# A change to a kernel

A Trainium2 kernel in Tile for eight cores. Each change is traced through the code before it is run; then its result is given, and at the end why.

## The inputs

From the reference program:

~~~python
D_MODEL = 1024
BATCH = 1
SEQ = 2048
DEPTH = 1
N_META = 16
D_MIX = D_MODEL
CONV_WIDTH = D_MIX // 4
HG_WIDTH = D_MIX // 2
HG_HEAD_DIM = 128
HG_HEADS = HG_WIDTH // HG_HEAD_DIM
POOL_WIDTH = D_MIX - CONV_WIDTH - HG_WIDTH
POOL_WINDOWS = (2, 4, 8, 16)
POOL_GROUPS = len(POOL_WINDOWS)
POOL_GROUP_DIM = POOL_WIDTH // POOL_GROUPS
SHORT_CONV_K = 3
FFN_CONV_K = 3
D_FF = 2816
CHUNK = 64
D_IN = 3 * CONV_WIDTH + 4 * HG_WIDTH + POOL_WIDTH
ALPHA = (2 * DEPTH) ** 0.25
BETA = (8 * DEPTH) ** -0.25
LN_EPS = 1e-5
RMS_EPS = 1e-6
F_FLOOR = 1e-30
SPLIT_SIZES = (CONV_WIDTH,) * 3 + (HG_WIDTH,) * 4 + (POOL_WIDTH,)
SPLIT_IDX = tuple(int(s) for s in np.cumsum(SPLIT_SIZES)[:-1])
kernel_name = "hymba_conv_hgrn2_pool_deepnorm"
_first_inputs = setup_float32
_narrow_inputs = setup_float32
~~~

The reference program's inputs, by name, type and shape, before any split over the cores:

~~~text
x: bfloat16 [1, 2048, 1024]
meta_tokens: bfloat16 [16, 1024]
hg_lower_bounds: bfloat16 [1, 512]
w_in: bfloat16 [1, 1024, 3072]
w_conv: bfloat16 [1, 256, 3]
w_pool: bfloat16 [1, 4, 64, 64]
pool_scale: bfloat16 [1, 256]
hg_norm_g: bfloat16 [1, 128]
w_o: bfloat16 [1, 1024, 1024]
ln1_g: bfloat16 [1, 1024]
ln1_b: bfloat16 [1, 1024]
w_up: bfloat16 [1, 1024, 5632]
w_ffn_conv: bfloat16 [1, 5632, 3]
b_ffn_conv: bfloat16 [1, 5632]
w_down: bfloat16 [1, 2816, 1024]
ln2_g: bfloat16 [1, 1024]
ln2_b: bfloat16 [1, 1024]
~~~

## The kernel

This version passes the check below. Parts that the changes do not touch are left out, as marked.

~~~python
import numpy as np
import ml_dtypes
import concourse.bass as bass
import concourse.tile as tile
from concourse import mybir
F32 = mybir.dt.float32
BF = mybir.dt.bfloat16
U8 = mybir.dt.uint8
ALU = mybir.AluOpType
ACTF = mybir.ActivationFunctionType
P = 128
HALO = 18
NT = 274
NY = 258
ALPHA = 2.0 ** 0.25
LN_EPS = 1e-5
RMS_EPS = 1e-6
F_FLOOR = 1e-30
WCOLS = 80
def input_shard_spec():
    return {}
def _core_table():
# ... lines 23 to 41 left out
    return t
def _masks():
    s = np.arange(P)[:, None]
    t = np.arange(P)[None, :]
    ms = [(s // 4 == t // 4) & (s <= t), (s // 16 == t // 16) & (s // 4 < t // 4), s // 16 < t // 16]
    m = np.stack(ms, 1).astype(np.uint8)
    return np.repeat(m[:, :, None, :], 4, axis=2)
def _consts():
    c = np.zeros((P, 4, P), np.float32)
    c[:, 0] = np.eye(P)
    c[:, 1] = 1.0
    c[:, 2] = np.eye(P) * ALPHA
    c[:, 3] = 1.0 / 1024
    return c.astype(ml_dtypes.bfloat16)
def _rev(ap):
    dims = [list(d) for d in ap.ap]
    st, n = dims[-1]
    dims[-1] = [-st, n]
    return bass.AP(tensor=ap.tensor, offset=ap.offset + st * (n - 1), ap=dims)
def kernel(tc, ins, outs):
    nc = tc.nc
    out = outs[0]
    PSUM = bass.MemoryType.PSUM
    with (
        nc.allow_low_precision("bf16 compute"),
        tc.tile_pool(name="cst", bufs=1) as cst,
        tc.tile_pool(name="big", bufs=1) as big,
        tc.tile_pool(name="work", bufs=2) as work,
        tc.tile_pool(name="psum", bufs=8, space=PSUM) as psum,
    ):
        def ps(name):
            return psum.tile([P, 512], F32, tag="ps", name=name)
# ... lines 74 to 77 left out
        OFF_B, OFF_C, OFF_D = 49152, 98304, 114688
        x2 = ins["x"][0]
        ct = cst.tile([P, WCOLS], F32, name="ct")
        cb16 = cst.tile([P, 4, P], BF, name="cb16")
        msk = cst.tile([P, 3, 512], U8, name="msk")
        xm = [big.tile([P, 1024], BF, offset=OFF_D + 2048 * i, name=f"xm{i}") for i in range(2)]
        xh = big.tile([HALO, 1024], BF, offset=OFF_D + 4096, name="xh")
        mh = big.tile([16, 1024], BF, offset=OFF_D + 6144, name="mh")
        w_in = ins["w_in"][0].rearrange("(k p) n -> p k n", p=P)
        cols = dict(f=(1280, 512), i=(1792, 512), q=(768, 512), g=(2304, 512),
                    p=(2816, 256), c=(0, 768))
        W = {}
        off = 0
        for nm, (c0, n) in cols.items():
            W[nm] = big.tile([P, 8, n], BF, offset=off, name=f"win_{nm}")
            off += 16 * n
        vecs = cst.tile([63, P], BF, name="vecs")
        fct = cst.tile([46, 384], BF, name="fct")
# ... lines 96 to 100 left out
        nc.sync.dma_start(ct[:], core_d[bass.ds(pid, 1)].rearrange("o p w -> p (o w)"))
        def load_w(nm, k0=0, k1=8):
            c0, n = cols[nm]
            nc.sync.dma_start(W[nm][:, k0:k1, :], w_in[:, k0:k1, c0:c0 + n])
# ... lines 105 to 115 left out
        nc.sync.dma_start(fct[44:46, :], ins["w_conv"][0].rearrange("(j p) t -> j (p t)", p=P))
        load_w("g")
        load_w("p")
        wpb = cst.tile([P, 2, P], BF, name="wpb")
        nc.gpsimd.memset(wpb[:], 0.0)
        ident = cb16[:, 0, :]
        ones = cb16[:, 1, :]
        aident = cb16[:, 2, :]
        mean = cb16[:, 3, :]
        dg = cst.tile([HALO, 36], BF, name="dg")
        nc.vector.tensor_copy(dg[:], ct[0:HALO, 32:68])
        hbig = cst.tile([P, 16], BF, name="hbig")
        nc.vector.tensor_scalar(hbig[:], ct[:, 0:16], -8192.0, 8192.0, ALU.mult, ALU.add)
        zero = cst.tile([P, 1], F32, name="zero")
        nc.vector.memset(zero[:], 0.0)
        epsr = cst.tile([P, 2], F32, name="epsr")
        nc.vector.memset(epsr[:, 0:1], RMS_EPS)
        nc.vector.memset(epsr[:, 1:2], LN_EPS)
        def region(start, end):
            at = [start]
            def alloc(name, shape, dtype):
                n = int(np.prod(shape[1:])) * mybir.dt.size(dtype)
                t = big.tile(shape, dtype, offset=at[0], name=name)
                at[0] += (n + 63) // 64 * 64
                assert at[0] <= end, (name, at[0] - end)
                return t
            return alloc
        dt = region(OFF_D + 8192, OFF_D + 61952)
        late = region(OFF_D, OFF_D + 8192)
        bt = region(OFF_B + 4 * 8192, OFF_C)
        NB = 288
        fg = bt("fg", [P, 4, NB], F32)
        R = bt("R", [P, 4, 272], F32)
# ... lines 149 to 151 left out
        KB = [[dt(f"K{i}", [P, 4, NB], BF) for i in range(4)]]
        KB.append([KB[0][3]] + [dt(f"K4_{i}", [P, 4, NB], BF) for i in range(1, 4)])
        K64 = dt("K64", [P, 4, NB], BF)
        KB.append([KB[1][3], KB[0][1], KB[0][2], K64])
        Q, Q4, Q16, Q64 = [dt(nm, [P, 4, NB], BF) for nm in ("Q", "Q4", "Q16", "Q64")]
# ... lines 157 to 161 left out
        D128 = dt("D128", [P, 4, 2], F32)
        itok = [dt(f"it{c}", [P if c < 2 else 32, 512], BF) for c in range(3)]
        kdT = [dt(f"kdT{c}", [P if c < 2 else 16, 4, P], BF) for c in range(3)]
        ssend = dt("ssend", [P, 520], BF)
        srecv = dt("srecv", [P, 8, 520], BF)
        CH = [(0, 128), (128, 128), (256, 32)]
# ... lines 168 to 177 left out
        def table_set(name, after):
            t = nc.scalar.preload_act_table_set(name)
            for a in after:
                tc.add_manual_dep(t.ins, a.ins.name, nosync, reason="table set follows the last user of the one before")
            return t
        def behind(inst, t):
            tc.add_manual_dep(inst.ins, t.ins.name, nosync, reason="uses the table set")
            return inst
        xT = cst.tile([P, 8, NT], BF, name="xT")
        for T in range(2):
            pt = psum.tile([P, 8, P], BF, tag="ps", name="pt")
            for k in range(8):
                nc.tensor.transpose(pt[:, k, :], xm[T][:, k * P:(k + 1) * P], ident)
            c0 = HALO + T * P
            nc.vector.tensor_copy(xT[:, 0:4, c0:c0 + P], pt[:, 0:4, :])
            nc.scalar.copy(xT[:, 4:8, c0:c0 + P], pt[:, 4:8, :])
# ... lines 194 to 199 left out
        A = [late("A0", [P, 4, NT], BF), late("A1", [P, 4, P + HALO], BF), late("A2", [32, 4, 32], BF)]
        for a in A:
            nc.gpsimd.memset(a[:], 0.0)
        def inproj(w, m):
            t = ps("pin")
            for k in range(8):
                nc.tensor.matmul(t[:, 0:NT], W[w][:, k, m * P:(m + 1) * P], xT[:, k, :], start=(k == 0), stop=(k == 7))
            return t
        K0 = KB[0][0]
        sigs = []
        tf = [ps(f"pf{h}") for h in range(4)]
        for k0 in (0, 4):
            for h in range(4):
# ... lines 213 to 224 left out
        t_silu = table_set("silu_and_others", sigs)
# ... lines 226 to 228 left out
        for c, (c0, n) in enumerate(CH):
# ... lines 230 to 234 left out
        for c in range(3):
            t = psum.tile([P, 4, P], BF, tag="ps", name="ptk")
# ... lines 237 to 246 left out
        with tc.collective(replica_groups=[list(range(8))], shared_outs=[srecv[:]], sems=1) as cc:
            (sem,) = cc.sems
            inc = cc.remote_dma_broadcast_einops(srecv[:], ssend[:], remote_sem=sem, repeat="R p f -> S p R f")
            cc.wait_inc(sem, inc, acquire=[srecv[:]])
            trig = cc.last_trigger
        def later(inst):
            tc.add_manual_dep(inst.ins, trig.ins.name, mybir.DependencyInfo(mybir.DependencyClass.Sync, mybir.DependencyReason.DATA), reason="weights queue behind the exchange")
        c0, n = cols["c"]
        later(nc.sync.dma_start(W["c"][:], w_in[:, :, c0:c0 + n]))
        for g in range(4):
            h = (g % 2) * 64
            later(nc.sync.dma_start(wpb[h:h + 64, g // 2, h:h + 64], ins["w_pool"][0, g]))
        wo = big.tile([P, 8, 1024], BF, offset=OFF_C, name="wo")
        later(nc.sync.dma_start(wo[:], ins["w_o"][0].rearrange("(k p) n -> p k n", p=P)))
        w_up = ins["w_up"][0].rearrange("(k p) (g n) -> p k g n", p=P, g=2)
        WU = {}
        def load_up(c, o):
            WU[c] = big.tile([P, 8, 2, 256], BF, offset=o, name=f"wup{c}")
            for g in range(2):
                later(nc.sync.dma_start(WU[c][:, :, g, :], w_up[:, :, g, 256 * c:256 * c + 256]))
        for c in range(4):
            load_up(c, OFF_B + 8192 * c)
        l2g = cst.tile([P, 1024], BF, name="l2g")
        l2b = cst.tile([P, 1024], BF, name="l2b")
# ... lines 271 to 282 left out
        def ksteps(lev, u, nblk, dec):
            for j in (1, 2, 3):
                s = KB[lev][j - 1]
                d = KB[lev][j]
                if u < 16:
                    sv = s[:].rearrange("p h (n b) -> p (h n) b", b=4 * u)
                    dv = d[:].rearrange("p h (n b) -> p (h n) b", b=4 * u)
                    D_ = dec[:, :, j:j + 1].to_broadcast([P, nblk, j * u])
                    nc.vector.tensor_mul(dv[:, :, 0:j * u], sv[:, :, 0:j * u], D_)
                    nc.scalar.copy(dv[:, :, j * u:j * u + u], KB[lev][0][:].rearrange("p h (n b) -> p (h n) b", b=4 * u)[:, :, j * u:j * u + u])
                else:
                    sv = s[:, :, 0:256].rearrange("p h (n b) -> p h n b", b=4 * u)
                    dv = d[:, :, 0:256].rearrange("p h (n b) -> p h n b", b=4 * u)
                    D_ = dec[:, :, :, j:j + 1].to_broadcast([P, 4, 4, j * u])
                    nc.vector.tensor_mul(dv[:, :, :, 0:j * u], sv[:, :, :, 0:j * u], D_)
                    nc.gpsimd.tensor_copy(dv[:, :, :, j * u:j * u + u], KB[lev][0][:, :, 0:256].rearrange("p h (n b) -> p h n b", b=4 * u)[:, :, :, j * u:j * u + u])
# ... lines 299 to 305 left out
        D16v = D16[:, :, 0:16].rearrange("p h (n b) -> p h n b", b=4)
# ... lines 307 to 310 left out
        D64v = D64[:].rearrange("p h (c two) -> p h c two", two=2)
        nc.vector.tensor_mul(D128[:].unsqueeze(3), D64v[:, :, :, 0:1], D64v[:, :, :, 1:2])
        def evac(lev, c, t, b, t0):
            n = CH[c][1]
            def v(x):
                x = x[:, :, 0:n]
                return x[:, :, t0:n] if b >= n else x.rearrange("p h (m b) -> p h m b", b=b)[:, :, :, t0:b]
            m = msk[0:n, lev, :].rearrange("p (h t) -> p h t", h=4)
            t = t[0:n, 0:4 * n].rearrange("p (h t) -> p h t", h=4)
            nc.vector.copy_predicated(v(A[c][:]), v(m), v(t))
        vt = cst.tile([P, 4, 64], F32, name="vt")
        for c, (c0, n) in enumerate(CH):
            t = ps("pA")
# ... lines 324 to 329 left out
        pv_ = psum.tile([P, 4, 64], BF, tag="ps", name="pv_")
# ... lines 331 to 335 left out
        fcb, l1g, l1b, psc, gno = vt[:, 0, 0:44], vt[:, 0, 44:52], vt[:, 0, 52:60], vt[:, 0, 60:62], vt[:, 0, 62:63]
        def fcw(jj, tp):
            return vt[:, 1 + tp, jj:jj + 1]
        def wcv(m, tp):
            return vt[:, 1 + tp, 44 + m:45 + m]
        Q4v = Q4[:].rearrange("p h (n b) -> p (h n) b", b=16)
        Q16v = Q16[:].rearrange("p h (n b) -> p (h n) b", b=16)
        nc.gpsimd.tensor_copy(Q16v[:, :, 0:4], Q4v[:, :, 0:4])
        nc.vector.tensor_mul(Q16v[:, :, 4:16].rearrange("p n (j b) -> p n j b", b=4), Q4v[:, :, 4:16].rearrange("p n (j b) -> p n j b", b=4),
                             E16[:].unsqueeze(3).to_broadcast([P, 72, 3, 4]))
        gs = late("gs", [P, 4, NY], BF)
        for c, (c0, n) in enumerate(CH):
            t = ps("pA")
            for h in range(4):
                for j in (1, 2, 3):
                    o_ = t[0:n, h * n:(h + 1) * n].rearrange("p (m b) -> p m b", b=16)[:, :, 4 * j:4 * j + 4]
                    r_ = Q4[:, h, c0:c0 + n].rearrange("p (m b) -> p m b", b=16)[:, :, 4 * j:4 * j + 4]
                    nc.tensor.matmul(o_, KB[1][j - 1][:, h, c0:c0 + n], r_, start=True, stop=True)
            evac(1, c, t, 16, 4)
        silus = []
        for h in range(4):
            t = inproj("g", h)
            silus.append(behind(nc.scalar.activation(gs[:, h, :], t[:, 16:NT], ACTF.Silu), t_silu))
        t_ln = table_set("natural_log_exp_and_others", silus)
        pd = []
        for m in range(2):
            t = inproj("p", m)
            v = work.tile([P, NT], F32, name="pv", tag="w", bufs=10)
            nc.scalar.copy(v[:], t[:, 0:NT])
            s = work.tile([P, NT], F32, name="pl_s", tag="w", bufs=10)
            s2 = work.tile([P, NT], F32, name="pl_s2", tag="w", bufs=10)
            nc.gpsimd.tensor_add(s[:, 1:NT], v[:, 1:NT], v[:, 0:NT - 1])
            if m == 0:
                nc.gpsimd.tensor_add(s2[64:128, 3:NT], s[64:128, 3:NT], s[64:128, 1:NT - 2])
                nc.gpsimd.tensor_copy(s2[0:64, 3:NT], s[0:64, 3:NT])
                fin = s2
            else:
                nc.gpsimd.tensor_add(s2[:, 3:NT], s[:, 3:NT], s[:, 1:NT - 2])
                s8 = work.tile([P, NT], F32, name="pl_s8", tag="w", bufs=10)
                nc.gpsimd.tensor_add(s8[:, 7:NT], s2[:, 7:NT], s2[:, 3:NT - 4])
                s16 = work.tile([P, NT], F32, name="pl_s16", tag="w", bufs=10)
                nc.gpsimd.tensor_add(s16[64:128, 16:NT], s8[64:128, 16:NT], s8[64:128, 8:NT - 8])
                nc.gpsimd.tensor_copy(s16[0:64, 16:NT], s8[0:64, 16:NT])
                fin = s16
            d = work.tile([P, NY], BF, name="pl_d", tag="wb", bufs=5)
            nc.vector.scalar_tensor_tensor(d[:], fin[:, 16:NT], ct[:, 70 + m:71 + m], v[:, 16:NT], ALU.mult, ALU.subtract)
            nc.vector.scalar_tensor_tensor(d[:, 0:1], fin[:, 16:17], ct[:, 68 + m:69 + m], v[:, 16:17], ALU.mult, ALU.subtract)
            pd.append(d)
        ksteps(2, 16, 16, D16v)
        nc.gpsimd.tensor_copy(Q64[:, :, 0:256].rearrange("p h (n b) -> p h n b", b=64)[:, :, :, 0:16],
                              Q16[:, :, 0:256].rearrange("p h (n b) -> p h n b", b=64)[:, :, :, 0:16])
        nc.gpsimd.tensor_copy(Q64[:, :, 256:272], Q16[:, :, 256:272])
        for j in (1, 2, 3):
            o_ = Q64[:, :, 0:256].rearrange("p h (n b) -> p h n b", b=64)[:, :, :, 16 * j:16 * j + 16]
            r_ = Q16[:, :, 0:256].rearrange("p h (n b) -> p h n b", b=64)[:, :, :, 16 * j:16 * j + 16]
            nc.vector.tensor_mul(o_, r_, E64[:, :, :, j - 1:j].to_broadcast([P, 4, 4, 16]))
        nc.vector.tensor_mul(Q64[:, :, 272:288], Q16[:, :, 272:288], D16[:, :, 16:17].to_broadcast([P, 4, 16]))
        t = ps("pAc")
        for h in range(4):
            nc.tensor.matmul(t[0:32, h * 32 + 16:h * 32 + 32], KB[2][0][:, h, 256:288], Q16[:, h, 272:288], start=True, stop=True)
        evac(2, 2, t, 128, 16)
        for c in range(2):
            c0 = 128 * c
            t = ps("pA")
            for h in range(4):
                for j in (1, 2, 3):
                    o_ = t[:, h * 128:(h + 1) * 128].rearrange("p (m b) -> p m b", b=64)[:, :, 16 * j:16 * j + 16]
                    r_ = Q16[:, h, c0:c0 + 128].rearrange("p (m b) -> p m b", b=64)[:, :, 16 * j:16 * j + 16]
                    nc.tensor.matmul(o_, KB[2][j - 1][:, h, c0:c0 + 128], r_, start=True, stop=True)
                nc.tensor.matmul(t[:, h * 128 + 64:h * 128 + 80], KB[2][0][:, h, c0:c0 + 128], Q16[:, h, c0 + 64:c0 + 80], start=True, stop=True)
            for h in range(4):
                nc.tensor.matmul(t[0:64, h * 128 + 64:h * 128 + 128], K64[:, h, c0:c0 + 64], Q64[:, h, c0 + 64:c0 + 128], start=True, stop=True, skip_group_check=True)
            evac(2, c, t, 128, 16)
        K64v = K64[:, :, 0:256].rearrange("p h (n b) -> p h n b", b=128)
        Q64v = Q64[:, :, 0:256].rearrange("p h (n b) -> p h n b", b=128)
        nc.vector.tensor_mul(K64v[:, :, :, 0:64], K64v[:, :, :, 0:64], D64v[:, :, :, 1:2].to_broadcast([P, 4, 2, 64]))
        nc.vector.tensor_mul(Q64v[:, :, :, 64:128], Q64v[:, :, :, 64:128], D64v[:, :, :, 0:1].to_broadcast([P, 4, 2, 64]))
        QC = dt("QC", [P, 4, HALO], BF)
        nc.vector.tensor_mul(QC[:], Q64[:, :, 256:NT], D128[:, :, 1:2].to_broadcast([P, 4, HALO]))
        t = ps("pAB")
        tv = t[:].rearrange("p (h t) -> p h t", h=4)
        for h in range(4):
            nc.tensor.matmul(tv[:, h, :], K64[:, h, 0:128], Q64[:, h, 128:256], start=True, stop=True)
        nc.scalar.copy(A[0][:, :, 128:256], tv)
        t = ps("pAC")
        tv = t[:, 0:8 * HALO].rearrange("p (c h t) -> p c h t", c=2, h=4)
        for h in range(4):
            nc.tensor.matmul(tv[:, 0, h, :], K64[:, h, 0:128], QC[:, h, :], start=True, stop=True)
            nc.tensor.matmul(tv[:, 1, h, :], K64[:, h, 128:256], Q64[:, h, 256:NT], start=True, stop=True)
        nc.scalar.copy(A[0][:, :, 256:NT], tv[:, 0])
        nc.scalar.copy(A[1][:, :, 128:146], tv[:, 1])
        nc.vector.tensor_mul(Q64[:, :, 128:256], Q64[:, :, 128:256], D128[:, :, 0:1].to_broadcast([P, 4, 128]))
        nc.vector.tensor_mul(QC[:], QC[:], D128[:, :, 0:1].to_broadcast([P, 4, HALO]))
        wgt = late("wgt", [P, 4, 8], F32)
        dall = late("dall", [P, 4, 8], F32)
        rd = srecv[:, :, 512:520].bitcast(F32).rearrange("p r h -> p h r")
        mk = ct[:, 16:24].unsqueeze(1).to_broadcast([P, 4, 8])
        imk = ct[:, 24:32].unsqueeze(1).to_broadcast([P, 4, 8])
        nc.vector.tensor_mul(dall[:], rd, mk)
        nc.vector.tensor_add(dall[:], dall[:], imk)
        nc.vector.memset(wgt[:, :, 7:8], 1.0)
        for j in range(6, -1, -1):
            nc.vector.tensor_mul(wgt[:, :, j:j + 1], wgt[:, :, j + 1:j + 2], dall[:, :, j + 1:j + 2])
        nc.vector.tensor_mul(wgt[:], wgt[:], mk)
        Sin = late("Sin", [P, 512], BF)
        dgm = dt("dgm", [P, 4, 7, P], BF)
        for h in range(4):
            for j in range(7):
                w_ = wgt[:, h, j:j + 1]
                if h < 2:
                    nc.vector.tensor_scalar(dgm[:, h, j, :], ident, w_, None, ALU.mult)
                elif h == 2:
                    nc.scalar.mul(dgm[:, h, j, :], ident, w_)
                else:
                    nc.gpsimd.tensor_scalar(dgm[:, h, j, :], ident, w_, None, ALU.mult)
        to = [ps(f"po{h}") for h in range(4)]
        for h in range(4):
            t = to[h]
            hs = slice(128 * h, 128 * h + 128)
            nc.tensor.matmul(t[:, 0:NT], itok[0][:, hs], A[0][:, h, :], start=True, stop=False, skip_group_check=True)
            nc.tensor.matmul(t[:, 128:NT], itok[1][:, hs], A[1][:, h, :], start=False, stop=False, skip_group_check=True)
            nc.tensor.matmul(t[:, 256:NT], itok[2][:, hs], A[2][:, h, 0:HALO], start=False, stop=False, skip_group_check=True)
        t = ps("pSin")
        for h in range(4):
            for j in range(7):
                nc.tensor.matmul(t[:, 128 * h:128 * h + 128], dgm[:, h, j, :], srecv[:, j, 128 * h:128 * h + 128], start=(j == 0), stop=(j == 6))
            nc.scalar.copy(Sin[:, 128 * h:128 * h + 128], t[:, 128 * h:128 * h + 128])
        yT = big.tile([P, 8, NY], BF, offset=0, name="yT")
        for h in range(4):
            t = to[h]
            hs = slice(128 * h, 128 * h + 128)
            nc.tensor.matmul(t[:, 0:256], Sin[:, hs], Q64[:, h, 0:256], start=False, stop=False, skip_group_check=True)
            nc.tensor.matmul(t[:, 256:NT], Sin[:, hs], QC[:, h, :], start=False, stop=True, skip_group_check=True)
            sq = work.tile([P, NY], BF, name="sq", tag="wb", bufs=5)
            nc.scalar.activation(sq[:], t[:, 16:NT], ACTF.Square)
            og = work.tile([P, NY], F32, name="og", tag="w", bufs=10)
            nc.vector.tensor_mul(og[:], t[:, 16:NT], gs[:, h, :])
            t2 = ps("pss")
            nc.tensor.matmul(t2[:, 0:NY], ones, sq[:], start=True, stop=True)
            rl = work.tile([P, NY], F32, name="rl", tag="w", bufs=10)
            behind(nc.scalar.activation(rl[:], t2[:, 0:NY], ACTF.Ln, bias=epsr[:, 0:1], scale=1.0 / 128), t_ln)
            behind(nc.scalar.activation(rl[:], rl[:], ACTF.Exp, scale=-0.5), t_ln)
            nc.vector.scalar_tensor_tensor(yT[:, 2 + h, :], og[:], gno, rl[:], ALU.mult, ALU.mult)
        for m in range(2):
            t2 = ps("ppool")
            nc.tensor.matmul(t2[:, 0:NY], wpb[:, m, :], pd[m][:], start=True, stop=True)
            nc.scalar.mul(yT[:, 6 + m, :], t2[:, 0:NY], psc[:, m:m + 1])
        def conv(m):
            tcc = inproj("c", 2 + m)
            cc_s = work.tile([P, NT], F32, name="cc_s", tag="w", bufs=10)
            nc.scalar.copy(cc_s[:], tcc[:, 0:NT])
            tcv = inproj("c", 4 + m)
            pr = work.tile([P, NT], F32, name="pr", tag="w", bufs=10)
            nc.vector.tensor_mul(pr[:], cc_s[:], tcv[:, 0:NT])
            cv = work.tile([P, NY], F32, name="cv", tag="w", bufs=10)
            nc.scalar.mul(cv[:], pr[:, 16:NT], wcv(m, 2))
            nc.vector.scalar_tensor_tensor(cv[:], pr[:, 15:NT - 1], wcv(m, 1), cv[:], ALU.mult, ALU.add)
            nc.vector.scalar_tensor_tensor(cv[:], pr[:, 14:NT - 2], wcv(m, 0), cv[:], ALU.mult, ALU.add)
            tcb = inproj("c", m)
            nc.vector.tensor_mul(yT[:, m, :], cv[:], tcb[:, 16:NT])
        conv(0)
        conv(1)
        for c in (4, 5):
            load_up(c, OFF_B + 8192 * c)
        for c in range(6, 11):
            load_up(c, 8192 * (c - 5))
        HW = NY // 2
        ln = region(OFF_D + 8192, OFF_D + 45056)
        z = ln("z", [P, 8, NY], BF)
        zsq = ln("zsq", [P, 8, NY], BF)
        x1 = big.tile([P, 8, NY], BF, offset=OFF_D + 56320, name="x1")
        KO = (0, 1, 6, 7, 2, 3, 4, 5)
        GRP = ((0, 1, 2), (3, 4, 5), (6, 7))
        tmq = [None, None]
        def mix(H, g):
            cs = slice(H * HW, H * HW + HW)
            fs = GRP[g]
            t = ps("pmix")
            for i_, f in enumerate(fs):
                for n_, k in enumerate(KO):
                    nc.tensor.matmul(t[:, i_ * HW:i_ * HW + HW], wo[:, k, f * P:(f + 1) * P], yT[:, k, cs], start=(n_ == 0), stop=(n_ == 7))
            f0, f1 = fs[0], fs[-1] + 1
            nc.vector.scalar_tensor_tensor(z[:, f0:f1, cs], xT[:, f0:f1, 16 + H * HW:16 + H * HW + HW], ALPHA,
                                           t[:, 0:HW * len(fs)].rearrange("p (f t) -> p f t", t=HW), ALU.mult, ALU.add)
            nc.scalar.activation(zsq[:, f0:f1, cs], z[:, f0:f1, cs], ACTF.Square)
        def stats(H, g):
            cs = slice(H * HW, H * HW + HW)
            if g == 0:
                tmq[H] = (ps("pmu"), ps("psq"))
            tm, tq = tmq[H]
            for f in GRP[g]:
                nc.tensor.matmul(tm[:, 0:HW], mean, z[:, f, cs], start=(f == 0), stop=(f == 7))
                nc.tensor.matmul(tq[:, 0:HW], mean, zsq[:, f, cs], start=(f == 0), stop=(f == 7))
        ND = [[ln(f"zn{H}{g}", [P, 2, HW], F32) for g in range(4)] for H in range(2)]
        lnx = []
        def norm1(H):
            cs = slice(H * HW, H * HW + HW)
            tm, tq = tmq[H]
# ... lines 534 to 542 left out
            return rs
        def apply1(H, rs):
            cs = slice(H * HW, H * HW + HW)
            for g in range(4):
                zn = ND[H][g]
                nc.vector.tensor_mul(zn[:], zn[:], rs[:].unsqueeze(1).to_broadcast([P, 2, HW]))
                for f in (2 * g, 2 * g + 1):
                    if f in (3, 5, 7):
                        nc.gpsimd.tensor_scalar(x1[:, f, cs], zn[:, f - 2 * g, :], l1g[:, f:f + 1], l1b[:, f:f + 1], ALU.mult, ALU.add)
                    else:
                        nc.scalar.activation(x1[:, f, cs], zn[:, f - 2 * g, :], ACTF.Identity, bias=l1b[:, f:f + 1], scale=l1g[:, f:f + 1])
# ... lines 554 to 570 left out
        WD = [big.tile([P, 11, 1024], BF, offset=OFF_D + 22528 * i, name=f"wdn{i}") for i in range(2)]
# ... lines 572 to 574 left out
        act = big.tile([P, 22, 256], BF, offset=OFF_D + 45056, name="act")
        def up_mm(t, j, g, c0, n):
            wt = WU[j // 2]
            o = (j % 2) * P
            for k in range(8):
                nc.tensor.matmul(t[:, c0:c0 + n], wt[:, k, g, o:o + P], x1[:, k, c0:c0 + n], start=(k == 0), stop=(k == 7))
        pre = {}
        silus2 = []
        NPRE = 4
        for H in range(2):
# ... lines 585 to 589 left out
        for j in range(22):
            u = []
            for g in range(2):
# ... lines 593 to 598 left out
                a = work.tile([P, 256], F32, name=f"u{g}", tag="w", bufs=10)
# ... lines 600 to 603 left out
            sl = work.tile([P, 256], F32, name="sl", tag="w", bufs=10)
# ... lines 605 to 607 left out
        for T in range(2):
# ... lines 609 to 615 left out
            st = work.tile([P, 2, 6], F32, name="st")
            for n_ in range(2):
                nc.vector.bn_stats(st[:, n_, :], tt[n_][:])
            mv = work.tile([P, 2], F32, name="mv")
            nc.vector.bn_aggr(mv[:], st[:].rearrange("p a b -> p (a b)"))
            r2 = work.tile([P, 2], F32, name="r2")
# ... lines 622 to 624 left out
            ob = work.tile([P, 1024], BF, name="ob")
# ... lines 626 to 630 left out
            gat = big.tile([P, 8, 1024], BF, offset=OFF_B + 16384 * T, name=f"gat{T}")
# ... lines 632 to 637 left out
~~~

## The check

Each version is built for the chip and then run in the instruction-level simulator with its race detector on. The run must end, and the outputs must be finite and agree with the reference within bounds. A version can fail by a data race, a semaphore race, a deadlock, NaN or inf, wrong values, a read of memory that it has not written, or a refusal by the build. The simulator fills memory that was never written with NaN and refuses most reads of bytes that still belong to an earlier tile. Tile gives a tile its slot at its first write; tiles of one tag take their slots in the order in which the code first writes them, while other ready work may be reordered; a deadlock over slots is found when the kernel is built.

## Change 1, to the kernel above

~~~diff
--- before.py
+++ after.py
@@ -118,6 +118,10 @@
         load_w("p")
         wpb = cst.tile([P, 2, P], BF, name="wpb")
         nc.gpsimd.memset(wpb[:], 0.0)
+        for g in range(4):
+            h = (g % 2) * 64
+            nc.sync.dma_start(wpb[h:h + 64, g // 2, h:h + 64], ins["w_pool"][0, g])
+        load_w("c")
         ident = cb16[:, 0, :]
         ones = cb16[:, 1, :]
         aident = cb16[:, 2, :]
@@ -183,7 +187,14 @@
         def behind(inst, t):
             tc.add_manual_dep(inst.ins, t.ins.name, nosync, reason="uses the table set")
             return inst
+        warm = cst.tile([P, 512], BF, name="warm")
+        nc.vector.memset(warm[:], 1.0)
+        tw = ps("warm")
+        def warmup(n):
+            for _ in range(n):
+                nc.tensor.matmul(tw[:], warm[:, 0:128], warm[:], start=True, stop=True)
         xT = cst.tile([P, 8, NT], BF, name="xT")
+        warmup(8)
         for T in range(2):
             pt = psum.tile([P, 8, P], BF, tag="ps", name="pt")
             for k in range(8):
@@ -205,6 +216,7 @@
             for k in range(8):
                 nc.tensor.matmul(t[:, 0:NT], W[w][:, k, m * P:(m + 1) * P], xT[:, k, :], start=(k == 0), stop=(k == 7))
             return t
+        warmup(3)
         K0 = KB[0][0]
         sigs = []
         tf = [ps(f"pf{h}") for h in range(4)]
@@ -251,11 +263,6 @@
             trig = cc.last_trigger
         def later(inst):
             tc.add_manual_dep(inst.ins, trig.ins.name, mybir.DependencyInfo(mybir.DependencyClass.Sync, mybir.DependencyReason.DATA), reason="weights queue behind the exchange")
-        c0, n = cols["c"]
-        later(nc.sync.dma_start(W["c"][:], w_in[:, :, c0:c0 + n]))
-        for g in range(4):
-            h = (g % 2) * 64
-            later(nc.sync.dma_start(wpb[h:h + 64, g // 2, h:h + 64], ins["w_pool"][0, g]))
         wo = big.tile([P, 8, 1024], BF, offset=OFF_C, name="wo")
         later(nc.sync.dma_start(wo[:], ins["w_o"][0].rearrange("(k p) n -> p k n", p=P)))
         w_up = ins["w_up"][0].rearrange("(k p) (g n) -> p k g n", p=P, g=2)
@@ -343,45 +350,6 @@
         nc.gpsimd.tensor_copy(Q16v[:, :, 0:4], Q4v[:, :, 0:4])
         nc.vector.tensor_mul(Q16v[:, :, 4:16].rearrange("p n (j b) -> p n j b", b=4), Q4v[:, :, 4:16].rearrange("p n (j b) -> p n j b", b=4),
                              E16[:].unsqueeze(3).to_broadcast([P, 72, 3, 4]))
-        gs = late("gs", [P, 4, NY], BF)
-        for c, (c0, n) in enumerate(CH):
-            t = ps("pA")
-            for h in range(4):
-                for j in (1, 2, 3):
-                    o_ = t[0:n, h * n:(h + 1) * n].rearrange("p (m b) -> p m b", b=16)[:, :, 4 * j:4 * j + 4]
-                    r_ = Q4[:, h, c0:c0 + n].rearrange("p (m b) -> p m b", b=16)[:, :, 4 * j:4 * j + 4]
-                    nc.tensor.matmul(o_, KB[1][j - 1][:, h, c0:c0 + n], r_, start=True, stop=True)
-            evac(1, c, t, 16, 4)
-        silus = []
-        for h in range(4):
-            t = inproj("g", h)
-            silus.append(behind(nc.scalar.activation(gs[:, h, :], t[:, 16:NT], ACTF.Silu), t_silu))
-        t_ln = table_set("natural_log_exp_and_others", silus)
-        pd = []
-        for m in range(2):
-            t = inproj("p", m)
-            v = work.tile([P, NT], F32, name="pv", tag="w", bufs=10)
-            nc.scalar.copy(v[:], t[:, 0:NT])
-            s = work.tile([P, NT], F32, name="pl_s", tag="w", bufs=10)
-            s2 = work.tile([P, NT], F32, name="pl_s2", tag="w", bufs=10)
-            nc.gpsimd.tensor_add(s[:, 1:NT], v[:, 1:NT], v[:, 0:NT - 1])
-            if m == 0:
-                nc.gpsimd.tensor_add(s2[64:128, 3:NT], s[64:128, 3:NT], s[64:128, 1:NT - 2])
-                nc.gpsimd.tensor_copy(s2[0:64, 3:NT], s[0:64, 3:NT])
-                fin = s2
-            else:
-                nc.gpsimd.tensor_add(s2[:, 3:NT], s[:, 3:NT], s[:, 1:NT - 2])
-                s8 = work.tile([P, NT], F32, name="pl_s8", tag="w", bufs=10)
-                nc.gpsimd.tensor_add(s8[:, 7:NT], s2[:, 7:NT], s2[:, 3:NT - 4])
-                s16 = work.tile([P, NT], F32, name="pl_s16", tag="w", bufs=10)
-                nc.gpsimd.tensor_add(s16[64:128, 16:NT], s8[64:128, 16:NT], s8[64:128, 8:NT - 8])
-                nc.gpsimd.tensor_copy(s16[0:64, 16:NT], s8[0:64, 16:NT])
-                fin = s16
-            d = work.tile([P, NY], BF, name="pl_d", tag="wb", bufs=5)
-            nc.vector.scalar_tensor_tensor(d[:], fin[:, 16:NT], ct[:, 70 + m:71 + m], v[:, 16:NT], ALU.mult, ALU.subtract)
-            nc.vector.scalar_tensor_tensor(d[:, 0:1], fin[:, 16:17], ct[:, 68 + m:69 + m], v[:, 16:17], ALU.mult, ALU.subtract)
-            pd.append(d)
-        ksteps(2, 16, 16, D16v)
         nc.gpsimd.tensor_copy(Q64[:, :, 0:256].rearrange("p h (n b) -> p h n b", b=64)[:, :, :, 0:16],
                               Q16[:, :, 0:256].rearrange("p h (n b) -> p h n b", b=64)[:, :, :, 0:16])
         nc.gpsimd.tensor_copy(Q64[:, :, 256:272], Q16[:, :, 256:272])
@@ -390,111 +358,198 @@
             r_ = Q16[:, :, 0:256].rearrange("p h (n b) -> p h n b", b=64)[:, :, :, 16 * j:16 * j + 16]
             nc.vector.tensor_mul(o_, r_, E64[:, :, :, j - 1:j].to_broadcast([P, 4, 4, 16]))
         nc.vector.tensor_mul(Q64[:, :, 272:288], Q16[:, :, 272:288], D16[:, :, 16:17].to_broadcast([P, 4, 16]))
-        t = ps("pAc")
-        for h in range(4):
-            nc.tensor.matmul(t[0:32, h * 32 + 16:h * 32 + 32], KB[2][0][:, h, 256:288], Q16[:, h, 272:288], start=True, stop=True)
-        evac(2, 2, t, 128, 16)
-        for c in range(2):
-            c0 = 128 * c
-            t = ps("pA")
-            for h in range(4):
-                for j in (1, 2, 3):
-                    o_ = t[:, h * 128:(h + 1) * 128].rearrange("p (m b) -> p m b", b=64)[:, :, 16 * j:16 * j + 16]
-                    r_ = Q16[:, h, c0:c0 + 128].rearrange("p (m b) -> p m b", b=64)[:, :, 16 * j:16 * j + 16]
-                    nc.tensor.matmul(o_, KB[2][j - 1][:, h, c0:c0 + 128], r_, start=True, stop=True)
-                nc.tensor.matmul(t[:, h * 128 + 64:h * 128 + 80], KB[2][0][:, h, c0:c0 + 128], Q16[:, h, c0 + 64:c0 + 80], start=True, stop=True)
-            for h in range(4):
-                nc.tensor.matmul(t[0:64, h * 128 + 64:h * 128 + 128], K64[:, h, c0:c0 + 64], Q64[:, h, c0 + 64:c0 + 128], start=True, stop=True, skip_group_check=True)
-            evac(2, c, t, 128, 16)
-        K64v = K64[:, :, 0:256].rearrange("p h (n b) -> p h n b", b=128)
-        Q64v = Q64[:, :, 0:256].rearrange("p h (n b) -> p h n b", b=128)
-        nc.vector.tensor_mul(K64v[:, :, :, 0:64], K64v[:, :, :, 0:64], D64v[:, :, :, 1:2].to_broadcast([P, 4, 2, 64]))
-        nc.vector.tensor_mul(Q64v[:, :, :, 64:128], Q64v[:, :, :, 64:128], D64v[:, :, :, 0:1].to_broadcast([P, 4, 2, 64]))
+        yT = big.tile([P, 8, NY], BF, offset=0, name="yT")
+        gs = late("gs", [P, 4, NY], BF)
         QC = dt("QC", [P, 4, HALO], BF)
-        nc.vector.tensor_mul(QC[:], Q64[:, :, 256:NT], D128[:, :, 1:2].to_broadcast([P, 4, HALO]))
-        t = ps("pAB")
-        tv = t[:].rearrange("p (h t) -> p h t", h=4)
-        for h in range(4):
-            nc.tensor.matmul(tv[:, h, :], K64[:, h, 0:128], Q64[:, h, 128:256], start=True, stop=True)
-        nc.scalar.copy(A[0][:, :, 128:256], tv)
-        t = ps("pAC")
-        tv = t[:, 0:8 * HALO].rearrange("p (c h t) -> p c h t", c=2, h=4)
-        for h in range(4):
-            nc.tensor.matmul(tv[:, 0, h, :], K64[:, h, 0:128], QC[:, h, :], start=True, stop=True)
-            nc.tensor.matmul(tv[:, 1, h, :], K64[:, h, 128:256], Q64[:, h, 256:NT], start=True, stop=True)
-        nc.scalar.copy(A[0][:, :, 256:NT], tv[:, 0])
-        nc.scalar.copy(A[1][:, :, 128:146], tv[:, 1])
-        nc.vector.tensor_mul(Q64[:, :, 128:256], Q64[:, :, 128:256], D128[:, :, 0:1].to_broadcast([P, 4, 128]))
-        nc.vector.tensor_mul(QC[:], QC[:], D128[:, :, 0:1].to_broadcast([P, 4, HALO]))
-        wgt = late("wgt", [P, 4, 8], F32)
-        dall = late("dall", [P, 4, 8], F32)
-        rd = srecv[:, :, 512:520].bitcast(F32).rearrange("p r h -> p h r")
-        mk = ct[:, 16:24].unsqueeze(1).to_broadcast([P, 4, 8])
-        imk = ct[:, 24:32].unsqueeze(1).to_broadcast([P, 4, 8])
-        nc.vector.tensor_mul(dall[:], rd, mk)
-        nc.vector.tensor_add(dall[:], dall[:], imk)
-        nc.vector.memset(wgt[:, :, 7:8], 1.0)
-        for j in range(6, -1, -1):
-            nc.vector.tensor_mul(wgt[:, :, j:j + 1], wgt[:, :, j + 1:j + 2], dall[:, :, j + 1:j + 2])
-        nc.vector.tensor_mul(wgt[:], wgt[:], mk)
-        Sin = late("Sin", [P, 512], BF)
-        dgm = dt("dgm", [P, 4, 7, P], BF)
-        for h in range(4):
-            for j in range(7):
-                w_ = wgt[:, h, j:j + 1]
-                if h < 2:
-                    nc.vector.tensor_scalar(dgm[:, h, j, :], ident, w_, None, ALU.mult)
-                elif h == 2:
-                    nc.scalar.mul(dgm[:, h, j, :], ident, w_)
+        QF = dt("QF", [P, 4, 256], BF)
+        QCF = dt("QCF", [P, 4, HALO], BF)
+        K128, Q128 = KB[0][0], Q
+        E = mybir.EngineType
+        with tc.manual_schedule(engines={E.PE, E.DVE, E.Pool}):
+            for c, (c0, n) in enumerate(CH):
+                t = ps("pA")
+                for h in range(4):
+                    for j in (1, 2, 3):
+                        o_ = t[0:n, h * n:(h + 1) * n].rearrange("p (m b) -> p m b", b=16)[:, :, 4 * j:4 * j + 4]
+                        r_ = Q4[:, h, c0:c0 + n].rearrange("p (m b) -> p m b", b=16)[:, :, 4 * j:4 * j + 4]
+                        nc.tensor.matmul(o_, KB[1][j - 1][:, h, c0:c0 + n], r_, start=True, stop=True)
+                evac(1, c, t, 16, 4)
+            ksteps(2, 16, 16, D16v)
+            K64v = K64[:, :, 0:256].rearrange("p h (n b) -> p h n b", b=128)
+            Q64v = Q64[:, :, 0:256].rearrange("p h (n b) -> p h n b", b=128)
+            K128v = K128[:, :, 0:256].rearrange("p h (n b) -> p h n b", b=128)
+            Q128v = Q128[:, :, 0:256].rearrange("p h (n b) -> p h n b", b=128)
+            nc.vector.tensor_mul(K128v[:, :, :, 0:64], K64v[:, :, :, 0:64], D64v[:, :, :, 1:2].to_broadcast([P, 4, 2, 64]))
+            nc.gpsimd.tensor_copy(K128v[:, :, :, 64:128], K64v[:, :, :, 64:128])
+            nc.vector.tensor_mul(Q128v[:, :, :, 64:128], Q64v[:, :, :, 64:128], D64v[:, :, :, 0:1].to_broadcast([P, 4, 2, 64]))
+            nc.gpsimd.tensor_copy(Q128v[:, :, :, 0:64], Q64v[:, :, :, 0:64])
+            nc.vector.tensor_mul(QC[:], Q64[:, :, 256:NT], D128[:, :, 1:2].to_broadcast([P, 4, HALO]))
+            silus = []
+            for h in range(4):
+                t = inproj("g", h)
+                silus.append(behind(nc.scalar.activation(gs[:, h, :], t[:, 16:NT], ACTF.Silu), t_silu))
+            t_ln = table_set("natural_log_exp_and_others", silus)
+            t = ps("pAc")
+            for h in range(4):
+                nc.tensor.matmul(t[0:32, h * 32 + 16:h * 32 + 32], KB[2][0][:, h, 256:288], Q16[:, h, 272:288], start=True, stop=True)
+            evac(2, 2, t, 128, 16)
+            for c in range(2):
+                c0 = 128 * c
+                t = ps("pA")
+                for h in range(4):
+                    for j in (1, 2, 3):
+                        o_ = t[:, h * 128:(h + 1) * 128].rearrange("p (m b) -> p m b", b=64)[:, :, 16 * j:16 * j + 16]
+                        r_ = Q16[:, h, c0:c0 + 128].rearrange("p (m b) -> p m b", b=64)[:, :, 16 * j:16 * j + 16]
+                        nc.tensor.matmul(o_, KB[2][j - 1][:, h, c0:c0 + 128], r_, start=True, stop=True)
+                    nc.tensor.matmul(t[:, h * 128 + 64:h * 128 + 80], KB[2][0][:, h, c0:c0 + 128], Q16[:, h, c0 + 64:c0 + 80], start=True, stop=True)
+                for h in range(4):
+                    nc.tensor.matmul(t[0:64, h * 128 + 64:h * 128 + 128], K64[:, h, c0:c0 + 64], Q64[:, h, c0 + 64:c0 + 128], start=True, stop=True, skip_group_check=True)
+                evac(2, c, t, 128, 16)
+            t = ps("pAB")
+            tv = t[:].rearrange("p (h t) -> p h t", h=4)
+            for h in range(4):
+                nc.tensor.matmul(tv[:, h, :], K128[:, h, 0:128], Q128[:, h, 128:256], start=True, stop=True)
+            nc.scalar.copy(A[0][:, :, 128:256], tv)
+            t = ps("pAC")
+            tv = t[:, 0:8 * HALO].rearrange("p (c h t) -> p c h t", c=2, h=4)
+            for h in range(4):
+                nc.tensor.matmul(tv[:, 0, h, :], K128[:, h, 0:128], QC[:, h, :], start=True, stop=True)
+                nc.tensor.matmul(tv[:, 1, h, :], K128[:, h, 128:256], Q64[:, h, 256:NT], start=True, stop=True)
+            nc.scalar.copy(A[0][:, :, 256:NT], tv[:, 0])
+            nc.scalar.copy(A[1][:, :, 128:146], tv[:, 1])
+            nc.gpsimd.tensor_copy(QF[:, :, 0:128], Q128[:, :, 0:128])
+            nc.vector.tensor_mul(QF[:, :, 128:256], Q128[:, :, 128:256], D128[:, :, 0:1].to_broadcast([P, 4, 128]))
+            nc.vector.tensor_mul(QCF[:], QC[:], D128[:, :, 0:1].to_broadcast([P, 4, HALO]))
+            wgt = late("wgt", [P, 4, 8], F32)
+            dall = late("dall", [P, 4, 8], F32)
+            rd = srecv[:, :, 512:520].bitcast(F32).rearrange("p r h -> p h r")
+            mk = ct[:, 16:24].unsqueeze(1).to_broadcast([P, 4, 8])
+            imk = ct[:, 24:32].unsqueeze(1).to_broadcast([P, 4, 8])
+            nc.vector.memset(wgt[:, :, 7:8], 1.0)
+            nc.vector.tensor_mul(dall[:], rd, mk)
+            nc.vector.tensor_add(dall[:], dall[:], imk)
+            for j in range(6, -1, -1):
+                nc.vector.tensor_mul(wgt[:, :, j:j + 1], wgt[:, :, j + 1:j + 2], dall[:, :, j + 1:j + 2])
+            nc.vector.tensor_mul(wgt[:], wgt[:], mk)
+            Sin = late("Sin", [P, 512], BF)
+            dgm = big.tile([P, 4, 7, P], BF, offset=OFF_B + 4 * 8192, name="dgm")
+            for h in (0, 2, 3, 1):
+                for j in range(7):
+                    w_ = wgt[:, h, j:j + 1]
+                    if h < 2:
+                        nc.vector.tensor_scalar(dgm[:, h, j, :], ident, w_, None, ALU.mult)
+                    elif h == 2:
+                        nc.scalar.mul(dgm[:, h, j, :], ident, w_)
+                    else:
+                        nc.gpsimd.tensor_scalar(dgm[:, h, j, :], ident, w_, None, ALU.mult)
+            pvs = []
+            for m in range(2):
+                t = inproj("p", m)
+                v = work.tile([P, NT], F32, name="pv", tag="w", bufs=10)
+                nc.scalar.copy(v[:], t[:, 0:NT])
+                pvs.append(v)
+            fins = []
+            for m in range(2):
+                v = pvs[m]
+                s = work.tile([P, NT], F32, name="pl_s", tag="w", bufs=10)
+                s2 = work.tile([P, NT], F32, name="pl_s2", tag="w", bufs=10)
+                nc.gpsimd.tensor_add(s[:, 1:NT], v[:, 1:NT], v[:, 0:NT - 1])
+                if m == 0:
+                    nc.gpsimd.tensor_add(s2[64:128, 3:NT], s[64:128, 3:NT], s[64:128, 1:NT - 2])
+                    nc.gpsimd.tensor_copy(s2[0:64, 3:NT], s[0:64, 3:NT])
+                    fins.append(s2)
                 else:
-                    nc.gpsimd.tensor_scalar(dgm[:, h, j, :], ident, w_, None, ALU.mult)
-        to = [ps(f"po{h}") for h in range(4)]
-        for h in range(4):
-            t = to[h]
-            hs = slice(128 * h, 128 * h + 128)
-            nc.tensor.matmul(t[:, 0:NT], itok[0][:, hs], A[0][:, h, :], start=True, stop=False, skip_group_check=True)
-            nc.tensor.matmul(t[:, 128:NT], itok[1][:, hs], A[1][:, h, :], start=False, stop=False, skip_group_check=True)
-            nc.tensor.matmul(t[:, 256:NT], itok[2][:, hs], A[2][:, h, 0:HALO], start=False, stop=False, skip_group_check=True)
-        t = ps("pSin")
-        for h in range(4):
-            for j in range(7):
-                nc.tensor.matmul(t[:, 128 * h:128 * h + 128], dgm[:, h, j, :], srecv[:, j, 128 * h:128 * h + 128], start=(j == 0), stop=(j == 6))
-            nc.scalar.copy(Sin[:, 128 * h:128 * h + 128], t[:, 128 * h:128 * h + 128])
-        yT = big.tile([P, 8, NY], BF, offset=0, name="yT")
-        for h in range(4):
-            t = to[h]
-            hs = slice(128 * h, 128 * h + 128)
-            nc.tensor.matmul(t[:, 0:256], Sin[:, hs], Q64[:, h, 0:256], start=False, stop=False, skip_group_check=True)
-            nc.tensor.matmul(t[:, 256:NT], Sin[:, hs], QC[:, h, :], start=False, stop=True, skip_group_check=True)
-            sq = work.tile([P, NY], BF, name="sq", tag="wb", bufs=5)
-            nc.scalar.activation(sq[:], t[:, 16:NT], ACTF.Square)
-            og = work.tile([P, NY], F32, name="og", tag="w", bufs=10)
-            nc.vector.tensor_mul(og[:], t[:, 16:NT], gs[:, h, :])
-            t2 = ps("pss")
-            nc.tensor.matmul(t2[:, 0:NY], ones, sq[:], start=True, stop=True)
-            rl = work.tile([P, NY], F32, name="rl", tag="w", bufs=10)
-            behind(nc.scalar.activation(rl[:], t2[:, 0:NY], ACTF.Ln, bias=epsr[:, 0:1], scale=1.0 / 128), t_ln)
-            behind(nc.scalar.activation(rl[:], rl[:], ACTF.Exp, scale=-0.5), t_ln)
-            nc.vector.scalar_tensor_tensor(yT[:, 2 + h, :], og[:], gno, rl[:], ALU.mult, ALU.mult)
-        for m in range(2):
-            t2 = ps("ppool")
-            nc.tensor.matmul(t2[:, 0:NY], wpb[:, m, :], pd[m][:], start=True, stop=True)
-            nc.scalar.mul(yT[:, 6 + m, :], t2[:, 0:NY], psc[:, m:m + 1])
-        def conv(m):
-            tcc = inproj("c", 2 + m)
-            cc_s = work.tile([P, NT], F32, name="cc_s", tag="w", bufs=10)
-            nc.scalar.copy(cc_s[:], tcc[:, 0:NT])
-            tcv = inproj("c", 4 + m)
-            pr = work.tile([P, NT], F32, name="pr", tag="w", bufs=10)
-            nc.vector.tensor_mul(pr[:], cc_s[:], tcv[:, 0:NT])
-            cv = work.tile([P, NY], F32, name="cv", tag="w", bufs=10)
-            nc.scalar.mul(cv[:], pr[:, 16:NT], wcv(m, 2))
-            nc.vector.scalar_tensor_tensor(cv[:], pr[:, 15:NT - 1], wcv(m, 1), cv[:], ALU.mult, ALU.add)
-            nc.vector.scalar_tensor_tensor(cv[:], pr[:, 14:NT - 2], wcv(m, 0), cv[:], ALU.mult, ALU.add)
-            tcb = inproj("c", m)
-            nc.vector.tensor_mul(yT[:, m, :], cv[:], tcb[:, 16:NT])
-        conv(0)
-        conv(1)
+                    nc.gpsimd.tensor_add(s2[:, 3:NT], s[:, 3:NT], s[:, 1:NT - 2])
+                    s8 = work.tile([P, NT], F32, name="pl_s8", tag="w", bufs=10)
+                    nc.gpsimd.tensor_add(s8[:, 7:NT], s2[:, 7:NT], s2[:, 3:NT - 4])
+                    s16 = work.tile([P, NT], F32, name="pl_s16", tag="w", bufs=10)
+                    nc.gpsimd.tensor_add(s16[64:128, 16:NT], s8[64:128, 16:NT], s8[64:128, 8:NT - 8])
+                    nc.gpsimd.tensor_copy(s16[0:64, 16:NT], s8[0:64, 16:NT])
+                    fins.append(s16)
+            t = ps("pSin")
+            for h in (0, 2, 3, 1):
+                for j in range(7):
+                    nc.tensor.matmul(t[:, 128 * h:128 * h + 128], dgm[:, h, j, :], srecv[:, j, 128 * h:128 * h + 128], start=(j == 0), stop=(j == 6))
+                nc.scalar.copy(Sin[:, 128 * h:128 * h + 128], t[:, 128 * h:128 * h + 128])
+            to = [ps(f"po{h}") for h in range(4)]
+            for h in range(4):
+                t = to[h]
+                hs = slice(128 * h, 128 * h + 128)
+                nc.tensor.matmul(t[:, 0:NT], itok[0][:, hs], A[0][:, h, :], start=True, stop=False, skip_group_check=True)
+                nc.tensor.matmul(t[:, 128:NT], itok[1][:, hs], A[1][:, h, :], start=False, stop=False, skip_group_check=True)
+                nc.tensor.matmul(t[:, 256:NT], itok[2][:, hs], A[2][:, h, 0:HALO], start=False, stop=False, skip_group_check=True)
+            for h in range(4):
+                t = to[h]
+                hs = slice(128 * h, 128 * h + 128)
+                nc.tensor.matmul(t[:, 0:256], Sin[:, hs], QF[:, h, :], start=False, stop=False, skip_group_check=True)
+                nc.tensor.matmul(t[:, 256:NT], Sin[:, hs], QCF[:, h, :], start=False, stop=True, skip_group_check=True)
+            og = [work.tile([P, NY], F32, name="og", tag="w", bufs=10) for h in range(4)]
+            def rms_a(h):
+                t = to[h]
+                sq = work.tile([P, NY], BF, name="sq", tag="wb", bufs=5)
+                nc.scalar.activation(sq[:], t[:, 16:NT], ACTF.Square)
+                nc.vector.tensor_mul(og[h][:], t[:, 16:NT], gs[:, h, :])
+                return sq
+            def rms_b(h, sq):
+                t2 = ps("pss")
+                nc.tensor.matmul(t2[:, 0:NY], ones, sq[:], start=True, stop=True)
+                rl = work.tile([P, NY], F32, name="rl", tag="w", bufs=10)
+                behind(nc.scalar.activation(rl[:], t2[:, 0:NY], ACTF.Ln, bias=epsr[:, 0:1], scale=1.0 / 128), t_ln)
+                behind(nc.scalar.activation(rl[:], rl[:], ACTF.Exp, scale=-0.5), t_ln)
+                return rl
+            def rms_c(h, rl):
+                nc.vector.scalar_tensor_tensor(yT[:, 2 + h, :], og[h][:], gno, rl[:], ALU.mult, ALU.mult)
+            def conv_a(m):
+                tcc = inproj("c", 2 + m)
+                cc_s = work.tile([P, NT], F32, name="cc_s", tag="w", bufs=10)
+                nc.scalar.copy(cc_s[:], tcc[:, 0:NT])
+                return cc_s
+            def conv_b(m, cc_s):
+                tcv = inproj("c", 4 + m)
+                pr = work.tile([P, NT], F32, name="pr", tag="w", bufs=10)
+                nc.vector.tensor_mul(pr[:], cc_s[:], tcv[:, 0:NT])
+                cv = work.tile([P, NY], F32, name="cv", tag="w", bufs=10)
+                nc.scalar.mul(cv[:], pr[:, 16:NT], wcv(m, 2))
+                return pr, cv
+            def conv_c(m, pr, cv):
+                nc.vector.scalar_tensor_tensor(cv[:], pr[:, 15:NT - 1], wcv(m, 1), cv[:], ALU.mult, ALU.add)
+                nc.vector.scalar_tensor_tensor(cv[:], pr[:, 14:NT - 2], wcv(m, 0), cv[:], ALU.mult, ALU.add)
+            def conv_d(m, cv):
+                tcb = inproj("c", m)
+                nc.vector.tensor_mul(yT[:, m, :], cv[:], tcb[:, 16:NT])
+            pd = [work.tile([P, NY], BF, name="pl_d", tag="wb", bufs=5) for m in range(2)]
+            def pool_d(m):
+                fin, v, d = fins[m], pvs[m], pd[m]
+                nc.vector.scalar_tensor_tensor(d[:], fin[:, 16:NT], ct[:, 70 + m:71 + m], v[:, 16:NT], ALU.mult, ALU.subtract)
+                nc.vector.scalar_tensor_tensor(d[:, 0:1], fin[:, 16:17], ct[:, 68 + m:69 + m], v[:, 16:17], ALU.mult, ALU.subtract)
+            def pool_m(m):
+                t2 = ps("ppool")
+                nc.tensor.matmul(t2[:, 0:NY], wpb[:, m, :], pd[m][:], start=True, stop=True)
+                nc.scalar.mul(yT[:, 6 + m, :], t2[:, 0:NY], psc[:, m:m + 1])
+            sq0 = rms_a(0)
+            sq1 = rms_a(1)
+            cc0 = conv_a(0)
+            rl0 = rms_b(0, sq0)
+            rl1 = rms_b(1, sq1)
+            sq2 = rms_a(2)
+            sq3 = rms_a(3)
+            rms_c(0, rl0)
+            x0 = conv_b(0, cc0)
+            rl2 = rms_b(2, sq2)
+            rl3 = rms_b(3, sq3)
+            rms_c(1, rl1)
+            conv_c(0, *x0)
+            cc1 = conv_a(1)
+            rms_c(2, rl2)
+            rms_c(3, rl3)
+            x1_ = conv_b(1, cc1)
+            pool_d(0)
+            pool_d(1)
+            conv_d(0, x0[1])
+            conv_c(1, *x1_)
+            pool_m(0)
+            pool_m(1)
+            conv_d(1, x1_[1])
         for c in (4, 5):
             load_up(c, OFF_B + 8192 * c)
         for c in range(6, 11):
@@ -504,12 +559,22 @@
         z = ln("z", [P, 8, NY], BF)
         zsq = ln("zsq", [P, 8, NY], BF)
         x1 = big.tile([P, 8, NY], BF, offset=OFF_D + 56320, name="x1")
-        KO = (0, 1, 6, 7, 2, 3, 4, 5)
+        KO = (2, 3, 4, 5, 6, 7, 0, 1)
         GRP = ((0, 1, 2), (3, 4, 5), (6, 7))
         tmq = [None, None]
         def mix(H, g):
             cs = slice(H * HW, H * HW + HW)
             fs = GRP[g]
+            if (H, g) == (0, 0):
+                tg = [ps("pmix") for f in fs]
+                for ks in (KO[0:6], KO[6:8]):
+                    for i_, f in enumerate(fs):
+                        for k in ks:
+                            nc.tensor.matmul(tg[i_][:, 0:HW], wo[:, k, f * P:(f + 1) * P], yT[:, k, cs], start=(k == KO[0]), stop=(k == KO[7]))
+                for i_, f in enumerate(fs):
+                    nc.vector.scalar_tensor_tensor(z[:, f, cs], xT[:, f, 16:16 + HW], ALPHA, tg[i_][:, 0:HW], ALU.mult, ALU.add)
+                    nc.scalar.activation(zsq[:, f, cs], z[:, f, cs], ACTF.Square)
+                return
             t = ps("pmix")
             for i_, f in enumerate(fs):
                 for n_, k in enumerate(KO):
~~~

### Trace

1. The diff, hunk by hunk.
 - Hunk 1: the `wpb` DMAs and `load_w("c")` move ahead of the exchange.
 - Hunk 2: `warm` (1024 B per partition), PSUM tile `tw` of tag `ps`, `warmup(8)`.
 - Hunk 3: `warmup(3)`.
 - Hunk 4: the old `later` loads of `W["c"]` and `wpb` go.
 - Hunk 5: the `gs`, level 1, `g`, `p` and `ksteps(2, ...)` blocks leave their place; the `Q64` fill now comes first.
 - Hunk 6: `manual_schedule` on PE, DVE and Pool; new `QF`, `QCF`; `K128, Q128 = KB[0][0], Q`; `dgm` moves to `OFF_B + 4 * 8192`; pool, RMS and conv are split and interleaved, tags `w` (10 slots), `wb` (5) and `ps` (8).
 - Hunk 7: `KO` is reordered and `mix(0, 0)` uses three `ps` tiles.

2. Early loads. Offsets in `W` run f 0, i 8192, q 16384, g 24576, p 32768, c 36864, and c ends at 36864 + 12288 = 49152 = `OFF_B`. No printed tile lies over c in that span. The `wpb` DMAs write blocks of a tile that `nc.gpsimd.memset(wpb[:], 0.0)` writes just before; both are accesses to one Tile-tracked tile, so the write after write gets a semaphore. Closed.

3. Warm-up. `nc.vector.memset(warm[:], 1.0)` precedes all reads of `warm`. Each matmul has K=128, M=128, N=512: 512 fp32 is one 2 KiB bank, which the Trainium skill's PSUM page gives as the limit. `tw` holds one of 8 slots from `warmup(8)` to `warmup(3)`, and nothing reads it. Its last matmul comes before the four `pf` tiles in the code, so it can be released without them. Closed.

4. Does the `Q64` fill need `ksteps(2, ...)`? It reads `Q16`, `E64` and `D16`; `ksteps(2)` writes `KB[2][1..3]`, which are `KB[0][1]`, `KB[0][2]` and `K64`. The sets are disjoint, so the swap is harmless.

5. Are `K128` and `Q128` safe aliases? `KB[1][0]` is `KB[0][3]` and `KB[2][0]` is `KB[1][3]`, so `KB[0][0]` is in neither later level. `K128` columns 0:64 and 64:128 of each 128 are both written before the `pAB` matmuls. `Q128` halves likewise, before `Q128[:, h, 128:256]` is read. `QF` gets 0:128 by the Pool copy and 128:256 by the multiply with `D128[..0:1]`; `QCF` is QC times the same. That matches the former in-place values: the first half of `K64` times D64 of the second, then the chunk factor on Q. Since `K64` and `Q64` are no longer overwritten, the `evac(2, c)` matmuls may follow the products. `pAC`'s second matmul uses `Q64[:, h, 256:NT]`, never rescaled before either. Closed.

6. Space and `dgm`. Removing `dgm` frees 7168 B in `dt`; `QF` adds 2048 and `QCF` 144 rounded to 192. The region shrinks. `dgm` at 81920 ends at 89088, over `fg` (81920 to 86528) and part of `R` (86528 to 90880). The lines that use `fg` and `R` are partly left out, so their last readers cannot be named; no printed line after the `dgm` write names either. This stays open but has no shown fault.

7. PSUM slots in the manual part. From `pSin` the first writes are pSin, po0 to po3, tcc0, pss0, pss1: 8. The next is `tcv` of `conv_b(0)`; `pSin` is freed by the `Sin` copies, which precede the po finishing matmuls by data. In addition po0 and po1 free after `rms_a(0)` and `rms_a(1)`. No cycle follows here.

8. Tag `wb`: sq0 to sq3, then pd0 and pd1 at `pool_d`. Each `sq` frees when its `pss` matmul ends, before `pool_d`. At most 5 are needed. Closed.

9. Tag `w`, 10 slots. The first writes in code order are: pv0, pv1, s(0), s2(0), s(1), s2(1), s8, s16. `s(0)`, `s(1)`, `s2(1)` and `s8` are read for the last time by Pool additions or copies that depend on nothing later, so their slots free. Four stay: pv0, pv1, s2(0) (`fins[0]`) and s16 (`fins[1]`). All four are read again by `pool_d`, which stands after `x1_ = conv_b(1, cc1)`.

10. Continue the count through the calls; `og` is allocated early, but the slot comes at first write.
 - `rms_a(0)`: og0, 5 live. `rms_a(1)`: og1, 6.
 - `conv_a(0)`: cc0, 7.
 - `rms_b(0)`: rl0, 8. `rms_b(1)`: rl1, 9.
 - `rms_a(2)`: og2, 10. `rms_a(3)`: og3, 11.
 The eleventh must wait for a release.

11. Can any of the ten free before og3 is written? og0 and rl0 end at `rms_c(0, rl0)`, og1 and rl1 at `rms_c(1, rl1)`, og2 at `rms_c(2, rl2)`. cc0 ends at `nc.vector.tensor_mul(pr[:], cc_s[:], tcv[:, 0:NT])`. pv0, pv1 and both fins end at `pool_d`. Every one of these readers is a DVE instruction, and each stands after `rms_a(3)`'s `nc.vector.tensor_mul(og[h][:], ...)`. DVE is named in `tc.manual_schedule(engines={E.PE, E.DVE, E.Pool})`, so it keeps code order. The og3 multiply waits for a slot that only instructions queued behind it on the same engine can free.

12. Could rl0 or rl1 be taken later, since ACT is not in the engine set? With og2 and og3 first the count would be 4 + og0, og1, cc0, og2, og3 = 9 and rl0 the tenth, and `rms_c(0)` could run. But tiles of one tag are first written in the order the code writes them: both `rms_b` calls precede `rms_a(2)`. This closes the escape. In the old code `rms_c`'s work followed each head's og and `pd` was formed at once, so far fewer tiles stayed live.

13. Remaining places. `KO` now ends with 0, 1; start and stop in the split `mix(0, 0)` use `KO[0]` and `KO[7]`, and each group has its own tile, hence its own bank. z columns and xT slices agree for H = 0. No fault.

14. Weighing: the tag `w` cycle is independent of timing and is met in slot assignment, before any simulated value. The `dgm` overlay is only unverified. The forecast is a slot deadlock, found at the build, at the write of og3.

Verdict before the run: it deadlocks (chance of passing: 6 in 100).

### Result

The version deadlocked.

~~~text
concourse.bass_interp.DeadlockException: Deadlock detected!
Tile gat0_2022 (needed by I-2023, InstRemoteDMABroadcastHostgenTriggerAnt from kernel.py::697) is waiting for a slot of tag 'offset=49152 bytes=16384 bufs=1 align_bytes=32' of pool 'big' (bufs=1); live tiles on the bytes of that tag's free slots: wup0_431, wup1_434.
Tile og_855 (needed by I-890, InstTensorTensor from kernel.py::491) is waiting for a slot of tag 'w' of pool 'work' (bufs=10); all of that tag's slots are held by cc_s_873, og_852, og_853, og_854, pl_s16_792, pl_s2_782, pv_768, pv_779, rl_877, rl_882.
Tile wup9_992 (needed by I-993, InstDMACopy from kernel.py::273) is waiting for a slot of tag 'offset=32768 bytes=8192 bufs=1 align_bytes=32' of pool 'big' (bufs=1); live tiles on the bytes of that tag's free slots: win_c_120.
Tile wup10_995 (needed by I-996, InstDMACopy from kernel.py::273) is waiting for a slot of tag 'offset=40960 bytes=8192 bufs=1 align_bytes=32' of pool 'big' (bufs=1); live tiles on the bytes of that tag's free slots: win_c_120.
If the tiles on a line above must be live at the same time, raise bufs= for their tag or give some of them another tag.
If tiles on the same bytes must be live at the same time, give one of them other bytes, for example with offset= or a larger ring window.
Core 0, ins I-891, InstTensorScalarPtr from kernel.py::501 deadlocked waiting for instruction I-890, InstTensorTensor from kernel.py::491 to start in instruction I-891
Core 0, ins I-902, InstTensorTensor from kernel.py::510 deadlocked waiting for instruction I-890, InstTensorTensor from kernel.py::491 to start in instruction I-902
Core 0, ins I-902, InstTensorTensor from kernel.py::510 deadlocked waiting for instruction I-891, InstTensorScalarPtr from kernel.py::501 to start in instruction I-902
Core 0, ins I-904, InstActivation from kernel.py::512 deadlocked waiting for instruction I-902, InstTensorTensor from kernel.py::510 to complete in instruction I-904
[cut]
~~~

## Trying a fix

Steps 9 to 11 found it: tile og_855 waits at I-890 for tag 'w', bufs=10, whose holders include pv_768, pv_779, pl_s2_782 and pl_s16_792. The repair must end those four tiles on DVE before og3; moving both pool_d calls adds no buffer.

~~~diff
--- before.py
+++ after.py
@@ -532,4 +532,6 @@
             rl0 = rms_b(0, sq0)
             rl1 = rms_b(1, sq1)
+            pool_d(0)
+            pool_d(1)
             sq2 = rms_a(2)
             sq3 = rms_a(3)
@@ -544,6 +546,4 @@
             rms_c(3, rl3)
             x1_ = conv_b(1, cc1)
-            pool_d(0)
-            pool_d(1)
             conv_d(0, x0[1])
             conv_c(1, *x1_)
~~~

Before pool_d nine 'w' tiles are live; it frees four, and og2 and og3 make seven. The later peak stays below ten. In 'wb', sq0, sq1, pd0, pd1 and sq2 fill five slots; sq3 takes that of sq0, freed by the earlier pss0 matmul. DVE now waits sooner for the Pool sums, which need nothing from later DVE work. Faults in wrong values, or in the left-out lines after this point, may still be hidden. Chance of passing: 85 in 100.

The patched version passed the check.

The passed check, which was not a run on a chip, confirms that earlier `pool_d` calls break the wait; it does not test them singly. The patch cures the fault, but DVE now waits for the Pool sums before og2, an overlap given up. "The repair must end those four tiles" is too strong: the message offers a larger `bufs` or another tag, and by the count `pool_d(0)` alone frees two slots.

## Why change 1 failed

A tile's slot frees only after its last use, here a read; a tag's first writes go in code order, as the statement under "The check" says. DVE is named in `manual_schedule` and keeps the written order. The write of og3 needs an eleventh slot of tag `w`, and the last readers of all ten holders are DVE instructions written after it, so none of them can free a slot for it. Before the change `pl_d` was formed inside the pool loop, each head's `yT` row followed its own `og`, and no manual order applied.

On a chip. The build stops while the instructions are being ordered, so no program exists and nothing reaches a chip.

On a chip. The build stops while the instructions are being ordered, so no program exists and nothing reaches a chip.

The trace in hindsight. Steps 9 to 11 decided it, and step 12 rightly shuts the escape through `rl`.

Step 2 is false where it says "No printed tile lies over c in that span." `load_up` puts `wup9` at 32768 to 40960 and `wup10` at 40960 to 49152, both over c's 36864 to 49152, and the message shows them waiting on `win_c_120`. They are no cause, since they only wait for the blocked readers of `W["c"]`.

Step 6 left open the readers of `fg` and `R`, which rest on left-out lines. The patched version keeps `dgm` at the same offset and passed, so that doubt is settled for the check.

To carry over. When a change fixes an engine's order and moves the last readers of shared-tag tiles later, count the tag's live tiles at each first write. Where they exceed its slots, check that some holder's last reader can run without the write that needs the slot: on the engine that keeps its order it must stand earlier, and on another engine it must not wait for that write, directly or through other instructions.
